# A change to a kernel

A Trainium2 kernel in Tile. Each change is traced through the code before it is run; then its result is given, and at the end why.

## The inputs

From the reference program:

~~~python
D_MODEL = 1024
BATCH = 1
SEQ = 1024
DEPTH = 2
N_EVEN = (DEPTH + 1) // 2
N_ODD = DEPTH // 2
DN_ALPHA = (2.0 * DEPTH) ** 0.25
DN_BETA = (8.0 * DEPTH) ** -0.25
RNN_WIDTH = D_MODEL // 2
RNN_HEADS = 8
RNN_HEAD_DIM = RNN_WIDTH // RNN_HEADS
CONV_WIDTH = 4
RG_C = 8.0
MLA_HEADS = 8
MLA_NOPE = 64
MLA_ROPE = 32
MLA_V = 64
MLA_Q_RANK = D_MODEL // 4
MLA_KV_RANK = D_MODEL // 8
MLA_WIDTH = MLA_HEADS * MLA_V
ROPE_THETA = 10000.0
Q_BLOCK = 128
AB_WIDTH = RNN_WIDTH + MLA_WIDTH
AB_IN = RNN_WIDTH + AB_WIDTH + MLA_Q_RANK + MLA_KV_RANK + MLA_ROPE
SSD_INNER = 2 * D_MODEL
SSD_HEAD_DIM = 64
SSD_HEADS = SSD_INNER // SSD_HEAD_DIM
SSD_GROUPS = 4
SSD_STATE = 128
SSD_CHUNK = 128
SSD_CONV_DIM = SSD_INNER + 2 * SSD_GROUPS * SSD_STATE
SSD_IN = SSD_INNER + SSD_CONV_DIM + SSD_HEADS
DEPTH_2 = 1
MIX_WIDTH = D_MODEL
ATTN_WIDTH = MIX_WIDTH // 2
SSM_WIDTH = MIX_WIDTH - ATTN_WIDTH
HEAD_DIM = 64
N_HEADS = ATTN_WIDTH // HEAD_DIM
BLOCK = 128
SSM_GROUP = 16
D_FF = 2816
def setup_inputs(seed=0):
    out = dict(first_inputs(seed))
    for name, value in second_inputs(seed + 1).items():
        if name != "x":
            out[name + "_2"] = value
    return out
def setup_inputs(seed=0):
    import zlib
    import numpy as np
    out = dict(_drawn_inputs(seed))
    spreads = {}
    factors = {'ab_conv_b': 2.693,
     'ab_gate_a_b': 8.0,
     'ab_gate_x_b': 8.0,
     'mla_q_norm': 8.0,
     'mla_kv_norm': 8.0,
     'ssd_conv_b': 4.148,
     'a_re_2': 200.0,
     'b_glu_2': 23.167,
     'ffn2_post_g_2': 3.542,
     'a_im_2': 33.296,
     'log_dt_2': 37.944,
     'b_re_2': 45.32,
     'b_im_2': 46.936,
     'c_re_2': 45.472,
     'c_im_2': 46.256}
    for name, (base, spread) in spreads.items():
        noise = np.random.default_rng([zlib.crc32(name.encode()), seed]).standard_normal(out[name].shape)
        drawn = base * np.exp(spread * noise) if base else spread * noise
        out[name] = __import__('jax').numpy.asarray(drawn.astype(out[name].dtype))
    for name, factor in factors.items():
        out[name] = (out[name] * factor).astype(out[name].dtype)
    return out
~~~

## The kernel

This version passes the check below. Parts that the changes do not touch are left out, as marked.

~~~python
import math
from contextlib import ExitStack, contextmanager
import numpy as np
import concourse.bass as bass
import concourse.tile as tile
from concourse import mybir
from concourse._compat import with_exitstack
from concourse.masks import make_identity
F32 = mybir.dt.float32
F32R = mybir.dt.float32r
I32 = mybir.dt.int32
AF = mybir.ActivationFunctionType
ALU = mybir.AluOpType
AX = mybir.AxisListType
P = 128
T = 1024
D = 1024
NT = T // P
NK = D // P
NEG = -1.0e30
SQRT2 = math.sqrt(2.0)
_PK = {}
_pk_n = 0
def _col(name, n):
    global _pk_n
    _PK[name] = (_pk_n, n)
    _pk_n += n
for _n, _c in (
    ("a_conv_w", 16), ("a_conv_b", 4), ("ga_b", 4), ("gx_b", 4), ("lam", 4), ("qn", 2), ("kvn", 1),
    ("s_conv_w", 96), ("s_conv_b", 24), ("s_small", 3), ("s_norm", 16), ("b_glu", 4),
    ("r_freq", 1), ("r_ph", 1), ("r_pb", 1), ("r_sgn", 1), ("s5_sgn", 1),
# ... lines 32 to 35 left out
def _pools(ctx, tc):
    K = Ctx()
    K.tc = tc
    K.nc = tc.nc
    K.pe, K.sp = mybir.EngineType.PE, mybir.EngineType.SP
    mk = lambda n, b, **kw: ctx.enter_context(tc.tile_pool(name=n, bufs=b, **kw))
    K.cp = mk("cst", 1)
    K.px = mk("px", 4)
    K.pp = mk("pp", 4)
    K.pq = mk("pq", 4)
    K.pr = mk("pr", 2)
    K.ps = mk("ps", 2)
    K.pl = mk("pl", 3)
    K.pwst = mk("pwst", 2)
    K.pwh = mk("pwh", 4)
    K.pwl = mk("pwl", 4)
    K.pt = mk("pt", 2)
    K.pA = mk("psA", 2, space=bass.MemoryType.PSUM)
    K.pB = mk("psB", 4, space=bass.MemoryType.PSUM)
    K.pd = mk("dr", 1, space=bass.MemoryType.DRAM)
    K.n = 0
    def nm(p):
        K.n += 1
        return f"{p}{K.n}"
    K.nm = nm
    K.X = lambda dt=F32R: K.px.tile([P, 4, 1024], dt, tag="x", name=nm("x"))
    K.P2 = lambda dt=F32: K.pp.tile([P, 2, 1024], dt, tag="p", name=nm("p"))
    K.Q2 = lambda dt=F32: K.pq.tile([P, 2, 1024], dt, tag="q", name=nm("q"))
    K.R2 = lambda dt=F32: K.pr.tile([P, 2, 1024], dt, tag="r", name=nm("r"))
    K.S = lambda dt=F32: K.ps.tile([P, 1024], dt, tag="s", name=nm("s"))
    K.L = lambda dt=F32: K.pl.tile([P, 1024], dt, tag="l", name=nm("l"))
    K.A = lambda: K.pA.tile([P, 1024], F32, tag="a", name=nm("pa"))
    K.B = lambda: K.pB.tile([P, 512], F32, tag="b", name=nm("pb"))
    K.DR = lambda shape, dt=F32: K.pd.tile(shape, dt, tag=nm("dt"), name=nm("d"))
    def small(cols, tag, dt=F32, bufs=2):
        return K.pt.tile([P, cols], dt, tag=tag, name=nm(tag), bufs=bufs)
    K.small = small
    return K
def anchor(K):
    for i in reversed(K.nc.cur_bb.bb.instructions):
        if i.engine == K.pe:
            return i
    return None
@contextmanager
def deferred(K, after):
    traced = K.nc.cur_bb.bb.instructions
    last = traced[-1]
    yield
    if after is None:
        return
    for i in reversed(K.nc.cur_bb.bb.instructions):
        if i is last:
            break
        if i.engine == K.sp or type(i).__name__ == "InstMemset":
            K.tc.add_manual_dep(i, after.name, mybir.DependencyInfo(
                mybir.DependencyClass.NoSync, mybir.DependencyReason.DATA), reason="deferred")
def split(K, hi, lo, src):
    K.nc.scalar.activation(hi, src, AF.Copy)
    K.nc.vector.tensor_tensor(lo, src, hi.bitcast(F32), ALU.subtract)
def wload(K, src, a, b):
    n = a * b
    st = K.pwst.tile([P, 1024], F32, tag="wst", name=K.nm("wst"))
    hi = K.pwh.tile([P, 1024], F32R, tag="whi", name=K.nm("whi"))
    lo = K.pwl.tile([P, 1024], F32R, tag="wlo", name=K.nm("wlo"))
    K.nc.sync.dma_start(st[:, :n].rearrange("p (a b) -> p a b", a=a), src)
    split(K, hi[:, :n], lo[:, :n], st[:, :n])
    v = lambda t: t[:, :n].rearrange("p (a b) -> p a b", a=a)
    return v(hi), v(lo)
def kp(ap):
    return ap.rearrange("(k p) c -> p k c", p=P)
def proj_list(K, ps, terms):
    n = len(terms)
    for k, (wh, wl, xh, xl) in enumerate(terms):
        for m, (w, x) in enumerate(((wh, xh), (wh, xl), (wl, xh))):
            for h in (0, 512):
                K.nc.tensor.matmul(ps[:, h:h + 512], w, x[:, h:h + 512],
                                   start=k == 0 and m == 0, stop=k == n - 1 and m == 2)
def proj_fm(K, ps, w, xt, nk=NK):
    proj_list(K, ps, [(w[0][:, k, :], w[1][:, k, :], xt("h", k), xt("l", k)) for k in range(nk)])
def transpose_tokens(K, xn, i, XT):
    for g in range(2):
        b = K.B()
        for q in range(4):
            K.nc.tensor.transpose(b[:, q * P:(q + 1) * P], xn[:, (4 * g + q) * P:(4 * g + q + 1) * P], K.ident)
        bv = b.rearrange("p (q t) -> p q t", q=4)
        hi = XT["h"][g][:, :, i * P:(i + 1) * P]
        lo = XT["l"][g][:, :, i * P:(i + 1) * P]
        split(K, hi, lo, bv)
def new_xt(K):
    XT = {"h": [K.X(), K.X()], "l": [K.X(), K.X()]}
    get = lambda s, k: XT[s][k // 4][:, k % 4, :]
    return XT, get
def col(K, name, j=0, n=1, p0=0, p1=P):
    c0, _ = _PK[name]
    return K.pk[p0:p1, c0 + j:c0 + j + n]
def exp_poly(K, out, x, r, k, ki):
    nc = K.nc
    big = 12582912.0
    nc.vector.tensor_scalar(r, x, -87.0, 87.0, ALU.max, ALU.min)
    nc.vector.tensor_scalar(k, r, 1.4426950408889634, big, ALU.mult, ALU.add)
    nc.vector.tensor_scalar(k, k, big, None, ALU.subtract)
    nc.vector.scalar_tensor_tensor(r, k, -0.693359375, r, ALU.mult, ALU.add)
    nc.vector.scalar_tensor_tensor(r, k, 2.12194440e-4, r, ALU.mult, ALU.add)
    nc.vector.tensor_scalar(ki, k, 127.0, 8388608.0, ALU.add, ALU.mult)
    nc.vector.tensor_scalar(k, r, 1.0 / 5040, None, ALU.mult)
    for n in (720, 120, 24, 6, 2, 1):
        nc.vector.scalar_tensor_tensor(k, k, 1.0 / n, r, ALU.add, ALU.mult)
    nc.vector.scalar_tensor_tensor(out, k, 1.0, ki.bitcast(F32), ALU.add, ALU.mult)
def softplus(K, out, x, e, s, q, ki):
    nc = K.nc
    nc.vector.tensor_scalar(e, x, -1.0, None, ALU.mult)
    nc.vector.tensor_tensor(e, e, x, ALU.min)
    exp_poly(K, e, e, s, q, ki)
    nc.vector.tensor_scalar(s, e, 2.0, None, ALU.add)
    nc.vector.reciprocal(s, s)
    nc.vector.tensor_tensor(s, s, e, ALU.mult)
    nc.vector.tensor_tensor(q, s, s, ALU.mult)
    nc.vector.tensor_scalar(e, q, 2.0 / 17, None, ALU.mult)
    for n in (15, 13, 11, 9, 7, 5, 3):
        nc.vector.scalar_tensor_tensor(e, e, 2.0 / n, q, ALU.add, ALU.mult)
    nc.vector.scalar_tensor_tensor(e, e, 2.0, s, ALU.add, ALU.mult)
    nc.vector.scalar_tensor_tensor(out, x, 0.0, e, ALU.max, ALU.add)
def rsqrt_col(K, out, v, n, scale, eps, mul=1.0):
    nc = K.nc
    t = K.small(3 * n, f"rs{n}")
    a, b, c = (t[:, j * n:(j + 1) * n] for j in range(3))
    nc.vector.tensor_scalar(a, v, scale, eps, ALU.mult, ALU.add)
    nc.scalar.activation(b, a, AF.Sqrt)
    nc.vector.reciprocal(b, b)
    nc.vector.tensor_tensor(c, b, b, ALU.mult)
    nc.vector.tensor_tensor(c, c, a, ALU.mult)
    nc.vector.tensor_scalar(c, c, -0.5, 1.5, ALU.mult, ALU.add)
    nc.vector.scalar_tensor_tensor(out, b, mul, c, ALU.mult, ALU.mult)
def sin_tables(K, pos, cos, sin, ang, n):
    nc = K.nc
    nc.sync.dma_start(n.bitcast(I32), pos.to_broadcast([P, T]))
    nc.vector.tensor_copy(ang, n.bitcast(I32))
    nc.vector.tensor_scalar(ang, ang, col(K, "r_freq"), None, ALU.mult)
    for out, ph, sgn in ((cos, 0.25, 1.0), (sin, 0.0, col(K, "r_sgn"))):
        turns_sin(K, out, ang, n, ph, sgn)
_C1 = 6.28125
_C2 = float((np.float32(2 * math.pi - _C1).view(np.uint32) & np.uint32(0xFFFFF000)).view(np.float32))
_C3 = 2 * math.pi - _C1 - _C2
def reduce_2pi(K, out, ang, n, ph):
    nc = K.nc
    big = 12582912.0
    nc.vector.tensor_scalar(n, ang, 1.0 / (2 * math.pi), ph, ALU.mult, ALU.add)
    nc.vector.tensor_scalar(n, n, big, None, ALU.add)
    nc.vector.tensor_scalar(n, n, big, None, ALU.subtract)
    nc.vector.scalar_tensor_tensor(out, n, -_C1, ang, ALU.mult, ALU.add)
    nc.vector.scalar_tensor_tensor(out, n, -_C2, out, ALU.mult, ALU.add)
    nc.vector.scalar_tensor_tensor(out, n, -_C3, out, ALU.mult, ALU.add)
    if ph:
        nc.vector.tensor_scalar(out, out, 2 * math.pi * ph, None, ALU.add)
    nc.vector.tensor_scalar(out, out, 3.1415925, -3.1415925, ALU.min, ALU.max)
def turns_sin(K, out, ang, n, ph, sgn):
    reduce_2pi(K, out, ang, n, ph)
    K.nc.scalar.activation(out, out, AF.Sin, scale=sgn)
def conv4(K, out, src, wname, j, nm, bname):
    nc = K.nc
    w = lambda k: col(K, wname, k * nm + j)
    nc.scalar.activation(out, src, AF.Identity, bias=col(K, bname, j), scale=w(3))
    for s in (1, 2, 3):
        nc.vector.scalar_tensor_tensor(out[:, s:], src[:, :T - s], w(3 - s), out[:, s:], ALU.mult, ALU.add)
def attention(K, qb_passes, table, scale, vt, out, p0, ring, chunks):
    nc = K.nc
    st = K.small(24, "ast", bufs=3)
    low, tot, rec = (st[:, 8 * n:8 * n + 8] for n in range(3))
    for j in range(4):
        n = 2 * j + 2
        sm = []
        a = None
        for u in range(2):
            qb = 2 * j + u
            kend = (qb + 1) * P
            if j > 1 or u == 0:
                a = K.A()
            av = a if j > 1 else a[:, 512 * u:512 * u + 512]
            ps = qb_passes(qb)
            for h in range(0, kend, 512):
                e = min(kend, h + 512)
                for m, (lt, rt) in enumerate(ps):
                    nc.tensor.matmul(av[:, h:e], lt, rt[:, h:e], start=m == 0, stop=m == len(ps) - 1)
            s = ring(kend)
            sm.append(s)
            off = 896 - P * qb
            nc.vector.tensor_tensor_reduce(
                s, av[:, :kend], table[:, off:off + kend], -scale, 3.0e38, ALU.add, ALU.min, low[:, qb:qb + 1])
            nc.scalar.activation(s, s, AF.Exp, bias=low[:, qb:qb + 1], scale=-1.0, accum_out=tot[:, qb:qb + 1])
        o = K.B()
        for k0 in range(0, n, 2):
            blocks = [(k, u) for k in (k0, k0 + 1) for u in range(2) if k <= 2 * j + u]
            w = len(blocks) * P
            b = K.B()
            for c, (k, u) in enumerate(blocks):
                nc.tensor.transpose(b[:, c * P:(c + 1) * P], sm[u][:, k * P:(k + 1) * P], K.ident)
            ph, pl = chunks()
            split(K, ph[:, :w], pl[:, :w], b[:, :w])
            for k in (k0, k0 + 1):
                c0, c1 = (256 * (k - k0), min(256 * (k - k0) + 256, w))
                for m, pp in enumerate((ph, pl)):
                    nc.tensor.matmul(o[:, 256 - (c1 - c0):256], vt(k), pp[:, c0:c1],
                                     start=k == 0 and m == 0, stop=k == n - 1 and m == 1)
        oj = out[:, 256 * j:256 * j + 256]
        nc.scalar.activation(oj, o[64:128, 0:256], AF.Copy)
        nc.vector.tensor_tensor(oj, o[0:64, 0:256], oj, ALU.add)
        if j % 2:
            h = j // 2
            nc.vector.reciprocal(rec[:, 4 * h:4 * h + 4], tot[:, 4 * h:4 * h + 4])
            b = K.B()
            for q in range(4):
                nc.tensor.transpose(b[:, q * P:(q + 1) * P], rec[:, 4 * h + q:4 * h + q + 1].to_broadcast([P, P]), K.ident)
            oh = out[:, 512 * h:512 * h + 512]
            nc.vector.tensor_tensor(oh, oh, b[p0:p0 + 64], ALU.mult)
def layer_a(K, I, XT, get):
    nc = K.nc
    for i in range(NT):
        x = K.L()
        nc.sync.dma_start(x, I["x"][i * P:(i + 1) * P, :])
        transpose_tokens(K, x, i, XT)
    cs, tmp = K.R2(), K.R2()
    sin_tables(K, I["pos"], cs[:, 0, :], cs[:, 1, :], tmp[:, 0, :], tmp[:, 1, :])
    lam = K.small(24, "lam", bufs=1)
    lx = lambda j: lam[:, 4 * j:4 * j + 4]
    nc.vector.tensor_scalar(lx(0), col(K, "lam", 0, 4), -1.0, None, ALU.mult)
    softplus(K, lx(1), lx(0), lx(2), lx(3), lx(4), lx(5).bitcast(I32))
    nc.vector.tensor_scalar(lx(1), lx(1), 4.0, None, ALU.mult)
    ydram = K.DR([8, P, T])
    gdram = [K.DR([P, T]) for _ in range(4)]
    w_in = kp(I["w_in"])
    wg = K.R2()[:, 0, :]
    nc.sync.dma_start(wg, I["w_gate"])
    wgv = wg.rearrange("p (a b) -> p a b", a=8)
    def rnn(m):
        a = K.A()
        proj_fm(K, a, wload(K, w_in[:, :, m * P:(m + 1) * P], NK, P), get)
        pa, pb = K.P2(), K.P2()
        xc, t, i, s = pa[:, 0, :], pa[:, 1, :], pb[:, 0, :], pb[:, 1, :]
        conv4(K, xc, a, "a_conv_w", m, 4, "a_conv_b")
        for dst, w, b in ((t, m, "ga_b"), (i, 4 + m, "gx_b")):
            g = K.A()
            for h in range(2):
                nc.tensor.matmul(g[:, h * 512:h * 512 + 512], wgv[:, w, :], xc[:, h * 512:h * 512 + 512], start=True, stop=True)
            nc.scalar.activation(dst, g, AF.Sigmoid, bias=col(K, b, m))
        nc.scalar.activation(t, t, AF.Tanh, scale=lam[:, 4 + m:5 + m])
        nc.vector.tensor_tensor(i, i, xc, ALU.mult)
        nc.scalar.activation(s, t, AF.Sqrt)
        nc.vector.tensor_scalar(xc, t, 1.0, None, ALU.add)
        nc.vector.reciprocal(xc, xc)
        nc.vector.tensor_tensor(s, s, xc, ALU.mult)
        nc.vector.scalar_tensor_tensor(i, i, 2.0, s, ALU.mult, ALU.mult)
        nc.vector.tensor_scalar(xc, xc, 2.0, -1.0, ALU.mult, ALU.add)
        nc.vector.tensor_tensor_scan(s, xc, i, 0.0, ALU.mult, ALU.add)
        return s
    rst = {}
    def low(c0, nt, name, scale):
        raws = []
        rq = K.Q2()
        ssq = K.B()
        for m in range(nt):
            a = K.A()
            proj_fm(K, a, wload(K, w_in[:, :, c0 + m * P:c0 + (m + 1) * P], NK, P), get)
            raw, sq = rq[:, m, :], K.S()
            nc.scalar.activation(raw, a, AF.Copy)
            nc.scalar.activation(sq, a, AF.Square)
            for i in range(NT):
                nc.tensor.matmul(ssq[:, m * 8 + i:m * 8 + i + 1], sq[:, i * P:(i + 1) * P], K.ones, start=True, stop=True)
            raws.append(raw)
        r = K.small(8, "rst" + name, bufs=1)
        v = K.small(8, "rsv" + name, bufs=1)
        nc.vector.tensor_copy(v, ssq[:, 0:8])
        for m in range(1, nt):
            nc.vector.tensor_tensor(v, v, ssq[:, m * 8:m * 8 + 8], ALU.add)
        rsqrt_col(K, r, v, 8, scale, 1e-6)
        outs = [K.Q2(F32R) for _ in range(nt)]
        for h in range(2):
            b = K.B()
            for q in range(4):
                nc.tensor.matmul(b[:, q * P:(q + 1) * P], r[:, 4 * h + q:4 * h + q + 1].to_broadcast([P, P]), K.ident, start=True, stop=True)
            for m in range(nt):
                rw = raws[m][:, h * 512:h * 512 + 512]
                nc.vector.scalar_tensor_tensor(rw, rw, col(K, name, m), b, ALU.mult, ALU.mult)
                split(K, outs[m][:, 0, h * 512:h * 512 + 512], outs[m][:, 1, h * 512:h * 512 + 512], rw)
        return outs
    hs = [rnn(0)]
    hs.append(rnn(1))
    cq = low(1536, 2, "qn", 1.0 / 256)
    hs.append(rnn(2))
    ckv = low(1792, 1, "kvn", 1.0 / 128)
    hs.append(rnn(3))
    kr = K.A()
    proj_fm(K, kr, wload(K, kp(I["w_rope"]), NK, P), get)
    kr_d = spill_pair(K)
    krf, krt = K.S(), K.S()
    nc.vector.tensor_tensor(krf[0:32], kr[0:32], cs[0:32, 0, :], ALU.mult)
    nc.vector.tensor_tensor(krt[0:32], kr[32:64], cs[32:64, 1, :], ALU.mult)
    nc.vector.tensor_tensor(krf[0:32], krf[0:32], krt[0:32], ALU.add)
    krl = K.L(F32R)
    krh = K.L(F32R)
    split(K, krh[0:32], krl[0:32], krf[0:32])
    nc.sync.dma_start(kr_d[0][0:32, :], krh[0:32].bitcast(F32))
    nc.sync.dma_start(kr_d[1][0:32, :], krl[0:32].bitcast(F32))
    for m in range(8):
        a = K.A()
        proj_fm(K, a, wload(K, w_in[:, :, 512 + m * P:512 + (m + 1) * P], NK, P), get)
        sg = K.S()
        nc.scalar.activation(sg, a, AF.Silu)
        if m < 4:
            nc.vector.tensor_tensor(sg, sg, hs[m], ALU.mult)
            nc.sync.dma_start(ydram[m], sg)
        else:
            nc.sync.dma_start(gdram[m - 4], sg)
    wq = [wload(K, I["w_q"][k * P:(k + 1) * P, :].unsqueeze(1), 1, 1024) for k in range(2)]
    wkv = wload(K, I["w_kv"].unsqueeze(1), 1, 1024)
    def qproj(c0):
        a = K.A()
        proj_list(K, a, [(wq[k][0][:, 0, c0:c0 + P], wq[k][1][:, 0, c0:c0 + P], cq[k][:, 0, :], cq[k][:, 1, :]) for k in range(2)])
        return a
# ... lines 354 to 368 left out
    V = lambda i: vt[i // 2][:, i % 2, :].rearrange("p (h d) -> p h d", h=8)
# ... lines 370 to 379 left out
    K.heads = []
    for p in range(4):
        yp = K.Q2()
        for u in range(2):
# ... lines 384 to 386 left out
            for z in range(2):
                for n in range(2):
                    d = st[:, 2 * z + n, :].bitcast(F32)
                    nc.sync.dma_start(d[0:64], qk_d[p][n][z][64 * u:64 * u + 64, :])
                    rs = qr_d[hd // 4][z][32 * (hd % 4):32 * (hd % 4) + 32, :] if n == 0 else kr_d[z][0:32, :]
                    nc.sync.dma_start(d[64:96], rs)
            Qh, Kh, Ql, Kl = (st[0:96, j, :] for j in range(4))
            def passes(qb):
                q = slice(qb * P, (qb + 1) * P)
                return [(Qh[:, q], Kh), (Qh[:, q], Kl), (Ql[:, q], Kh)]
# ... lines 397 to 402 left out
    def __init__(self, K, n):
        self.t = [K.X(F32) for _ in range(n)]
        self.v = [t.rearrange("p a b -> p (a b)") for t in self.t]
        self.i, self.c = 0, 0
    def __call__(self, n):
        if self.c + n > 4096:
            self.i, self.c = (self.i + 1) % len(self.t), 0
        c, self.c = self.c, self.c + n
        return self.v[self.i][:, c:c + n]
class Chunks:
    def __init__(self, K):
        self.t = [K.P2(F32R) for _ in range(4)]
        self.n = 0
    def __call__(self):
        self.n += 1
        t = self.t[self.n // 2 % 4][:, self.n % 2, :]
        return t[:, 0:512], t[:, 512:1024]
def spill_pair(K):
    return [K.DR([P, T]) for _ in range(2)]
def stash(K, src, dram, rows=P):
    hi, lo = K.L(F32R), K.L(F32R)
    split(K, hi[:rows], lo[:rows], src)
    K.nc.sync.dma_start(dram[0][:rows, :], hi[:rows].bitcast(F32))
    K.nc.sync.dma_start(dram[1][:rows, :], lo[:rows].bitcast(F32))
def layernorm(K, z, g, b):
    nc = K.nc
    t = K.small(16, "lnt", bufs=3)
    for h in range(2):
        nc.vector.bn_stats(t[:, 6 * h:6 * h + 6], z[:, 512 * h:512 * h + 512])
    nc.vector.bn_aggr(t[:, 12:14], t[:, 0:12].rearrange("p (a b) -> p a b", a=2))
    rsqrt_col(K, t[:, 14:15], t[:, 13:14], 1, 1.0, 1e-5)
    nc.vector.scalar_tensor_tensor(t[:, 15:16], t[:, 12:13], -1.0, t[:, 14:15], ALU.mult, ALU.mult)
    nc.scalar.activation(z, z, AF.Identity, bias=t[:, 15:16], scale=t[:, 14:15])
    nc.vector.tensor_tensor(z, z, g, ALU.mult)
    nc.gpsimd.tensor_tensor(z, z, b, ALU.add)
def out_tile(K, ps, w, yv, n):
    for k in range(n):
        yh, yl = yv(k)
        for m, (l, r) in enumerate(((yh, w[k][0]), (yh, w[k][1]), (yl, w[k][0]))):
            for h in (0, 512):
                K.nc.tensor.matmul(ps[:, h:h + 512], l, r[:, h:h + 512],
                                   start=k == 0 and m == 0, stop=k == n - 1 and m == 2)
def out_half(K, ps, w, y, h):
    n = len(y)
    for k in range(n):
        for m, (l, r) in enumerate(((y[k][0], w[k][0]), (y[k][0], w[k][1]), (y[k][1], w[k][0]))):
            K.nc.tensor.matmul(ps, l, r[:, h:h + 512], start=k == 0 and m == 0, stop=k == n - 1 and m == 2)
def stream_rows(K, dram, k0, i):
    st = K.L()
    K.nc.sync.dma_start(st[:, 0:512].rearrange("p (k t) -> p k t", k=4),
                        dram[k0:k0 + 4, :, i * P:(i + 1) * P].rearrange("k p t -> p k t"))
    y = K.S(F32R)
    split(K, y[:, 0:512], y[:, 512:1024], st[:, 0:512])
    return [(y[:, k * P:(k + 1) * P], y[:, 512 + k * P:512 + (k + 1) * P]) for k in range(4)]
def rows_of(w_out, k):
    return w_out[k * P:(k + 1) * P, :].unsqueeze(1)
def wrow(K, w_out, k):
    h, l = wload(K, rows_of(w_out, k), 1, 1024)
    return h[:, 0, :], l[:, 0, :]
def layer_a_out(K, I, ydram, x1, XT):
# ... lines 463 to 481 left out
    with deferred(K, an[-1]):
        nc.sync.dma_start(g, I["ab_ln_g"].to_broadcast([P, D]))
        nc.sync.dma_start(b, I["ab_ln_b"].to_broadcast([P, D]))
    an = an[-2:]
    for i in range(NT):
# ... lines 487 to 498 left out
def setup(K, I):
    nc = K.nc
    K.ident = K.cp.tile([P, P], F32, tag="ident", name="ident")
    make_identity(nc, K.ident)
    K.ones = K.cp.tile([P, 1], F32, tag="ones", name="ones")
    nc.vector.memset(K.ones, 1.0)
    K.pk = K.cp.tile([P, _pk_n], F32, tag="pk", name="pk")
    nc.sync.dma_start(K.pk, I["pk"])
def ssd_layer(K, I, XT, get, x1, yd):
# ... lines 508 to 510 left out
    sf = sc.rearrange("p a b -> p (a b)")
    dtT, csT, w2T, ecs, cdb = (sf[:, 256 * j:256 * j + 256] for j in range(5))
    tri = sf[:, 1280:1408]
    dsk = sf[:, 1408:1440]
# ... lines 515 to 517 left out
    nc.sync.dma_start(sel, I["sel"])
    nc.sync.dma_start(dsk, I["s_d"].to_broadcast([P, 32]))
    a = K.A()
    proj_fm(K, a, wload(K, kp(I["s_w_dt"]), NK, P), get)
# ... lines 522 to 524 left out
    for j in range(4):
        nc.scalar.activation(cs[32 * j:32 * j + 32], a[32 * j:32 * j + 32, 256 * j:256 * j + 256], AF.Identity,
                             bias=col(K, "s_small", 0)[32 * j:32 * j + 32])
    softplus(K, dt, cs, e, s, q, ki.bitcast(I32))
    an = K.small(8, "an", bufs=1)
    exp_poly(K, an[:, 0:1], col(K, "s_small", 1), an[:, 1:2], an[:, 2:3], an[:, 3:4].bitcast(I32))
    nc.vector.tensor_scalar(e, dt, an[:, 0:1], -1.0, ALU.mult, ALU.mult)
    nc.vector.memset(on, 1.0)
# ... lines 533 to 538 left out
    for c in range(2):
        sl = slice(128 * c, 128 * c + 128)
        nc.scalar.activation(w2[:, sl], cs[:, sl], AF.Exp, bias=cs[:, 128 * c + 127:128 * c + 128], scale=-1.0)
    nc.vector.tensor_tensor(w2, w2, dt, ALU.mult)
    b, b2 = K.B(), K.B()
# ... lines 544 to 547 left out
        nc.tensor.transpose(b2[:, 128 * c:128 * c + 128], w2[:, sl], K.ident)
    nc.vector.tensor_copy(sf[:, 0:512], b)
    nc.vector.tensor_copy(w2T, b2[:, 0:256])
    nc.tensor.matmul(b2[:, 256:512], sel, csT, start=True, stop=True)
    nc.scalar.activation(ecs, csT, AF.Exp)
    nc.scalar.activation(cdb, b2[:, 256:512], AF.Exp)
    def proj(g):
        bc = K.Q2()
        for j, (c0, cj) in enumerate(((4096 + g * P, 16 + g), (4608 + g * P, 20 + g))):
            a = K.A()
            proj_fm(K, a, wload(K, w_in[:, :, c0:c0 + P], NK, P), get)
            conv4(K, bc[:, j, :], a, "s_conv_w", cj, 24, "s_conv_b")
            nc.scalar.activation(bc[:, j, :], bc[:, j, :], AF.Silu)
        xs = [K.P2().rearrange("p a (b c) -> p (a b) c", b=2) for _ in range(2)]
        for m in range(4):
            a = K.A()
            c0 = 2048 + g * 512 + m * P
            proj_fm(K, a, wload(K, w_in[:, :, c0:c0 + P], NK, P), get)
            f = K.L()
            conv4(K, f, a, "s_conv_w", 4 * g + m, 24, "s_conv_b")
            nc.scalar.activation(f, f, AF.Silu)
            for h in range(2):
                b = K.B()
                for q in range(4):
                    nc.tensor.transpose(b[:, q * P:(q + 1) * P], f[:, (4 * h + q) * P:(4 * h + q + 1) * P], K.ident)
                nc.scalar.activation(xs[h][:, :, m * P:(m + 1) * P], b.rearrange("p (q t) -> p q t", q=4), AF.Copy)
        sz = [K.Q2().rearrange("p a (b c) -> p (a b) c", b=2) for _ in range(2)]
        for hf in range(2):
            c0 = g * 512 + hf * 256
            w = [wload(K, w_in[:, 4 * k:4 * k + 4, c0:c0 + 256], 4, 256) for k in range(2)]
            for h in range(2):
                a = K.A()
                for q in range(4):
                    o = a[:, q * 256:q * 256 + 256]
                    tk = slice((4 * h + q) * P, (4 * h + q + 1) * P)
                    for k in range(NK):
                        wh, wl = (w[k // 4][m][:, k % 4, :] for m in range(2))
                        xh, xl = get("h", k)[:, tk], get("l", k)[:, tk]
                        nc.tensor.matmul(o, xh, wh, start=k == 0, stop=False)
                        nc.tensor.matmul(o, xh, wl, start=False, stop=False)
                        nc.tensor.matmul(o, xl, wh, start=False, stop=k == NK - 1)
                nc.scalar.activation(sz[h][:, :, hf * 256:hf * 256 + 256], a.rearrange("p (q c) -> p q c", q=4), AF.Silu)
        return bc, xs, sz
    def scan(g, bc, xs, sz):
        hv = lambda t: t.rearrange("p (h d) -> p h d", h=8)
        for c in range(8):
            k0 = (c % 2) * 128 + (c // 2) * 32 + 8 * g
            per_head = lambda t, n: t[:, k0:k0 + 8].unsqueeze(2).to_broadcast([P, 8, n])
            Bc, Cc = bc[:, 0, c * P:(c + 1) * P], bc[:, 1, c * P:(c + 1) * P]
            X = xs[c // 4][:, c % 4, :]
            rf = K.R2().rearrange("p a b -> p (a b)")
            m, xdt, xw = rf[:, 0:1024], rf[:, 1024:1536], rf[:, 1536:2048]
            ys = K.S()
            y, cbm, bt = ys[:, 0:512], ys[:, 512:640], ys[:, 640:768]
            mv = m.rearrange("p (h l) -> p h l", h=8)
            nc.sync.dma_start(mv, cs_d[8 * g:8 * g + 8, c * P:(c + 1) * P].partition_broadcast(P))
            b = K.B()
            nc.tensor.matmul(b[:, 0:128], Bc, Cc, start=True, stop=True)
            nc.tensor.transpose(b[:, 128:256], Bc, K.ident)
            nc.vector.tensor_tensor(cbm, b[:, 0:128], tri, ALU.mult)
            nc.scalar.activation(bt, b[:, 128:256], AF.Copy)
            nc.vector.tensor_tensor(mv, mv, per_head(csT, P), ALU.subtract)
            nc.vector.tensor_scalar(m, m, 0.0, None, ALU.min)
            nc.scalar.activation(m, m, AF.Exp)
            nc.vector.tensor_tensor(mv, mv, cbm.unsqueeze(1).to_broadcast([P, 8, P]), ALU.mult)
            nc.vector.tensor_tensor(hv(xdt), hv(X), per_head(dtT, 64), ALU.mult)
            nc.vector.tensor_tensor(hv(xw), hv(X), per_head(w2T, 64), ALU.mult)
            nc.gpsimd.tensor_tensor(hv(y), hv(X), dsk[:, 8 * g:8 * g + 8].unsqueeze(2).to_broadcast([P, 8, 64]), ALU.mult)
            yo = K.B()
            for h in range(8):
                nc.tensor.matmul(yo[:, 64 * h:64 * h + 64], mv[:, h, :], xdt[:, 64 * h:64 * h + 64], start=True, stop=True)
            nc.vector.tensor_tensor(y, yo, y, ALU.add)
            if c:
                yp = K.B()
                nc.tensor.matmul(yp, Cc, prev, start=True, stop=True)
                nc.vector.tensor_tensor(hv(xdt), hv(yp), per_head(ecs, 64), ALU.mult)
                nc.vector.tensor_tensor(y, y, xdt, ALU.add)
            if c < 7:
                st = K.B()
                nc.tensor.matmul(st, bt, xw, start=True, stop=True)
                if c:
                    nc.vector.tensor_tensor(hv(prev), hv(prev), per_head(cdb, 64), ALU.mult)
                    nc.vector.tensor_tensor(prev, prev, st, ALU.add)
                else:
                    nc.vector.tensor_copy(prev, st)
            nc.vector.tensor_tensor(y, y, sz[c // 4][:, c % 4, :], ALU.mult)
            t = K.small(2, "yss", bufs=3)
            nc.scalar.activation(xw, y, AF.Square, accum_out=t[:, 0:1])
            rsqrt_col(K, t[:, 1:2], t[:, 0:1], 1, 1.0 / 512, 1e-6)
            nc.vector.tensor_scalar(y, y, t[:, 1:2], None, ALU.mult)
            yt = K.B()
            for q in range(4):
                nc.tensor.transpose(yt[:, q * P:(q + 1) * P], y[:, q * P:(q + 1) * P], K.ident)
            nc.scalar.activation(xdt, yt, AF.Copy)
            nc.sync.dma_start(yd[4 * g:4 * g + 4, :, c * P:(c + 1) * P].rearrange("m p t -> p m t"),
                              xdt.rearrange("p (m t) -> p m t", m=4))
    ops = proj(0)
    for g in range(4):
        K.scan3 = anchor(K)
        scan(g, *ops)
        if g < 3:
            ops = proj(g + 1)
def ssd_out(K, I, yd, x1, x2, XT, pre_g):
    nc = K.nc
    w_out = I["s_w_out"]
    zd = K.DR([T, D])
    def wsplit(h, l, st, k):
        g = col(K, "s_norm", k)
        nc.scalar.activation(h, st, AF.Copy, scale=g)
        nc.vector.scalar_tensor_tensor(l, st, g, h.bitcast(F32), ALU.mult, ALU.subtract)
    def wring(k):
        st = K.pwst.tile([P, 1024], F32, tag="wst", name=K.nm("wst"))
        hi = K.pwh.tile([P, 1024], F32R, tag="whi", name=K.nm("whi"))
        lo = K.pwl.tile([P, 1024], F32R, tag="wlo", name=K.nm("wlo"))
        nc.sync.dma_start(st, w_out[k * P:(k + 1) * P, :])
        wsplit(hi, lo, st, k)
        return hi, lo
    w = {k: wring(k) for k in range(4)}
    xw = [K.X() for _ in range(4)]
    for k in range(4, 12):
        st = K.pwst.tile([P, 1024], F32, tag="wst", name=K.nm("wst"))
        nc.sync.dma_start(st, w_out[k * P:(k + 1) * P, :])
        h, l = xw[k // 4 - 1][:, k % 4, :], xw[1 + k // 4][:, k % 4, :]
        wsplit(h, l, st, k)
        w[k] = (h, l)
    an = [K.scan3] * 2
    for i in range(NT):
        yv = []
        with deferred(K, an[i]):
            for g in range(3):
                yv += stream_rows(K, yd, 4 * g, i)
            x = K.L()
            nc.sync.dma_start(x, x1[i * P:(i + 1) * P, :])
        a = K.A()
        out_tile(K, a, w, lambda k: yv[k], 12)
        an.append(anchor(K))
        nc.vector.scalar_tensor_tensor(x, x, SQRT2, a, ALU.mult, ALU.add)
        nc.sync.dma_start(zd[i * P:(i + 1) * P, :], x)
    w = [wring(k) for k in range(12, 16)]
    q1, q2 = K.Q2(), K.Q2()
    g, b, pg = q1[:, 0, :], q1[:, 1, :], q2[:, 0, :]
    with deferred(K, an[-4]):
        for r, v in ((g, I["ssd_ln_g"]), (b, I["ssd_ln_b"]), (pg, pre_g)):
            nc.sync.dma_start(r, v.to_broadcast([P, D]))
    an = an[-2:]
    for i in range(NT):
        with deferred(K, an[i]):
            yv = stream_rows(K, yd, 12, i)
            zl = K.L()
            nc.sync.dma_start(zl, zd[i * P:(i + 1) * P, :])
        a = K.A()
# ... lines 699 to 706 left out
def pre_norm(K, x, sq, pg, i, XT):
    t = K.small(2, "pns", bufs=3)
    K.nc.scalar.activation(sq, x, AF.Square, accum_out=t[:, 0:1])
    rsqrt_col(K, t[:, 1:2], t[:, 0:1], 1, 1.0 / D, 1e-6)
    K.nc.vector.scalar_tensor_tensor(sq, x, t[:, 1:2], pg, ALU.mult, ALU.mult)
    transpose_tokens(K, sq, i, XT)
def post_norm(K, y, x, sq, pg, mul):
    t = K.small(2, "pon", bufs=3)
    K.nc.scalar.activation(sq, y, AF.Square, accum_out=t[:, 0:1])
    rsqrt_col(K, t[:, 1:2], t[:, 0:1], 1, 1.0 / D, 1e-6, mul)
    K.nc.vector.scalar_tensor_tensor(y, y, t[:, 1:2], pg, ALU.mult, ALU.mult)
    K.nc.vector.tensor_tensor(x, x, y, ALU.add)
N_HID = 22
def ffn(K, w_in, w_out, get, xin, post_g, next_g, done):
# ... lines 721 to 723 left out
    with deferred(K, anchor(K)):
        nc.sync.dma_start(rows[:, 0, :], post_g.to_broadcast([P, D]))
        if next_g is not None:
            nc.sync.dma_start(rows[:, 1, :], next_g.to_broadcast([P, D]))
    scr = []
    acc = [K.P2() for _ in range(4)]
    blocks = [[2 * j, 2 * j + 1] for j in range(9)] + [[18, 19, 20, 21]]
    hid = {}
    def hidden(t):
        ga = K.A()
        proj_fm(K, ga, wload(K, w_in[:, :, t * P:(t + 1) * P], NK, P), get)
        up = K.A()
        proj_fm(K, up, wload(K, w_in[:, :, 2816 + t * P:2816 + (t + 1) * P], NK, P), get)
        s = K.S()
        nc.scalar.activation(s, ga, AF.Silu)
        nc.vector.tensor_tensor(s, s, up, ALU.mult)
        h = K.Q2(F32R)
        split(K, h[:, 0, :], h[:, 1, :], s)
        hid[t] = h
    def project(b, blk):
        w = []
        for t in blk:
            h, l = wload(K, w_out[t * P:(t + 1) * P, :].unsqueeze(1), 1, 1024)
            w.append((h[:, 0, :], l[:, 0, :]))
        last_ = b == len(blocks) - 1
        an = [anchor(K)] * 2
        for i in range(NT):
# ... lines 751 to 758 left out
            if b == 0:
                nc.scalar.activation(y, a, AF.Copy)
            else:
                nc.vector.tensor_tensor(y, y, a, ALU.add)
            an.append(anchor(K))
            if last_:
                if i == 1:
                    scr.append(K.R2())
                s = scr[0][:, i // 2 % 2, :] if i % 2 else K.S()
                post_norm(K, y, x, s, rows[:, 0, :], 0.5)
                done(i, x, s, rows[:, 1, :])
# ... lines 770 to 778 left out
def s5_prep(K, I):
    nc = K.nc
    V = nc.vector
    R = K.R2().rearrange("p a b -> p (a b)")
# ... lines 783 to 787 left out
    K.rho = K.cp.tile([P, 32], F32, tag="rho", name="rho")
    nc.sync.dma_start(nr, I["steps"].to_broadcast([P, P]))
    nc.sync.dma_start(eye, I["eye16"])
    nc.sync.dma_start(dsk, I["s5_d"])
# ... lines 792 to 794 left out
    nc.sync.dma_start(t[:, 0:96], I["s5_a"])
    ki = c(6).bitcast(I32)
    exp_poly(K, dt, c(2), c(4), c(5), ki)
    V.tensor_tensor(x, are, dt, ALU.mult)
# ... lines 799 to 808 left out
    V.scalar_tensor_tensor(cm1, sn, -2.0, sn, ALU.mult, ALU.mult)
    nc.scalar.activation(th, x, AF.Tanh, scale=0.5)
    V.scalar_tensor_tensor(th, mag, 1.0, th, ALU.add, ALU.mult)
    V.memset(Ar(0), 1.0)
# ... lines 813 to 819 left out
    V.tensor_tensor(rec, rec, c(4), ALU.add)
    V.reciprocal(rec, rec)
    cr, ci, crs, cis, cin = (c(j) for j in range(20, 25))
    V.tensor_tensor(cr, nre, are, ALU.mult)
# ... lines 824 to 827 left out
    V.tensor_tensor(c(4), nre, aim, ALU.mult)
    V.tensor_tensor(ci, ci, c(4), ALU.subtract)
    V.tensor_tensor(ci, ci, rec, ALU.mult)
    sgn = col(K, "s5_sgn")
# ... lines 832 to 834 left out
    for k in range(2, 9):
        V.tensor_tensor(Ar(k), Ar(k - 1), Ar(1), ALU.mult)
        V.tensor_tensor(c(4), Ai(k - 1), Ai(1), ALU.mult)
        V.tensor_tensor(Ar(k), Ar(k), c(4), ALU.subtract)
        V.tensor_tensor(Ai(k), Ar(k - 1), Ai(1), ALU.mult)
        V.tensor_tensor(c(4), Ai(k - 1), Ar(1), ALU.mult)
        V.tensor_tensor(Ai(k), Ai(k), c(4), ALU.add)
    gc = lambda a: a.rearrange("p (g c) -> p g c", c=16)
    g16 = lambda a: a.unsqueeze(2).to_broadcast([P, 32, 16])
    bt = K.Q2()
    bs, tmp = bt[:, 0, :], bt[:, 1, :]
# ... lines 846 to 851 left out
    K.s5 = {n: K.DR([4, P, 1024]) for n in ("w1", "g", "tp", "cos", "sin")}
    O = K.s5
# ... lines 854 to 858 left out
    for blk in range(4):
# ... lines 860 to 862 left out
        for k in range(8):
            A_ = lambda f: f(7 - k)[:, 8 * blk:8 * blk + 8].unsqueeze(2).to_broadcast([P, 8, 16])
# ... lines 865 to 882 left out
        for k in range(8):
            A_ = lambda f: f(k + 1)[:, 8 * blk:8 * blk + 8].unsqueeze(2).to_broadcast([P, 8, 16])
            V.tensor_tensor(gv[:, :, k, :], c1, A_(Ar), ALU.mult)
            V.tensor_tensor(tt, c2, A_(Ai), ALU.mult)
            V.tensor_tensor(gv[:, :, k, :], gv[:, :, k, :], tt, ALU.subtract)
        nc.sync.dma_start(O["g"][blk], gt)
        kt = wt[:, 0, :]
# ... lines 890 to 898 left out
        dd = cc[0:16, 512:640].rearrange("p (g c) -> p g c", g=8)
        V.tensor_tensor(dd, eye.unsqueeze(1).to_broadcast([16, 8, 16]), dsk[:, 8 * blk:8 * blk + 8].unsqueeze(2).to_broadcast([16, 8, 16]), ALU.mult)
        V.tensor_tensor(kv[:, :, 0, :], kv[:, :, 0, :], dd, ALU.add)
        for s in range(8):
# ... lines 903 to 906 left out
        an, n, o = ano[:, 0, :], ano[:, 1, :], wt[:, 1, :]
        V.tensor_tensor(an.rearrange("p (g n) -> p g n", g=8), nr.unsqueeze(1).to_broadcast([P, 8, P]),
                        ph[:, 8 * blk:8 * blk + 8].unsqueeze(2).to_broadcast([P, 8, P]), ALU.mult)
        turns_sin(K, o, an, n, 0.25, 1.0)
        nc.sync.dma_start(O["cos"][blk], o)
        turns_sin(K, an, an, n, 0.0, 1.0)
        nc.sync.dma_start(O["sin"][blk], an)
def s5_block(K, blk, U):
    nc = K.nc
    V = nc.vector
    O = K.s5
# ... lines 918 to 921 left out
    for h in range(2):
        b = K.B()
        for q in range(4):
            g = 4 * h + q
            nc.tensor.transpose(b[:, q * P:(q + 1) * P], U[:, g * P:(g + 1) * P], K.ident)
        nc.scalar.activation(ut[:, 512 * h:512 * h + 512], b, AF.Copy)
    G = [slice(g * P, (g + 1) * P) for g in range(8)]
    top, bot = slice(0, 64), slice(64, 128)
    for h in range(2):
# ... lines 931 to 934 left out
        H = slice(512 * h, 512 * h + 512)
# ... lines 936 to 938 left out
    V.tensor_tensor(t1[top], t1[top], t2[top], ALU.add)
    V.tensor_tensor(t1[bot], t1[bot], t2[bot], ALU.subtract)
    g3 = lambda a: a.rearrange("p (g n) -> p g n", g=8)
    nc.scalar.activation(g3(t2), K.rho[:, 8 * blk:8 * blk + 8].unsqueeze(2).to_broadcast([P, 8, P]), AF.Copy)
    V.memset(g3(t2)[:, :, 0:1], 0.0)
    V.tensor_tensor_scan(t1, t2, t1, 0.0, ALU.mult, ALU.add)
# ... lines 945 to 947 left out
    xp = sin
    V.tensor_tensor(g3(xp)[top, :, 1:], g3(t2)[top, :, :-1], g3(w1)[top, :, :-1], ALU.subtract)
    V.tensor_tensor(g3(xp)[bot, :, 1:], g3(t2)[bot, :, :-1], g3(w1)[bot, :, :-1], ALU.add)
    V.memset(g3(xp)[:, :, 0:1], 0.0)
# ... lines 952 to 959 left out
def mix_layer(K, I, get, ydram):
# ... lines 961 to 963 left out
    U = [ub[b // 2][:, b % 2, :] for b in range(4)]
    for hf in range(2):
        w = [wload(K, w_in[:, 4 * k:4 * k + 4, 1536 + hf * 256:1792 + hf * 256], 4, 256) for k in range(2)]
        for h in range(2):
# ... lines 968 to 978 left out
            for b in range(2):
                ov = U[2 * hf + b].rearrange("p (g s c) -> p s g c", g=8, s=8)[:, 4 * h:4 * h + 4]
                for q in range(4):
                    nc.scalar.activation(ov[:, q], av[:, q, b], AF.Copy)
    for b in range(4):
        s5_block(K, b, U[b])
# ... lines 985 to 990 left out
    V = lambda i: vt[i // 2][:, i % 2, :].rearrange("p (h d) -> p h d", h=8)
# ... lines 992 to 1031 left out
    K.heads = []
    for p in range(4):
        yp = K.R2()
        for u in range(2):
            st = K.X()
            tb = K.L()
            K.heads.append(anchor(K))
            with deferred(K, K.heads[-2] if len(K.heads) > 1 else K.heads[-1]):
                nc.sync.dma_start(tb, I["dil"][2 * p + u])
            r = slice(64 * u, 64 * u + 64)
# ... lines 1042 to 1044 left out
            def passes(qb):
                q = st[:, 0, qb * P:(qb + 1) * P]
                return [(q, st[:, 1, :]), (q, st[:, 2, :])]
# ... lines 1048 to 1050 left out
def mix_out(K, I, ydram, x3, x4, XT, pre_g):
# ... lines 1052 to 1056 left out
    for i in range(NT):
# ... lines 1058 to 1060 left out
        for h in (0, 512):
            b = K.B()
            out_half(K, b, w, yv, h)
            nc.scalar.activation(x[:, h:h + 512], b, AF.Copy)
        an.append(anchor(K))
        nc.sync.dma_start(zd[i * P:(i + 1) * P, :], x)
    w = [wrow(K, w_out, k) for k in range(4)]
    rows = K.R2()
    with deferred(K, an[-1]):
        nc.sync.dma_start(rows[:, 0, :], I["mix_post_g"].to_broadcast([P, D]))
        nc.sync.dma_start(rows[:, 1, :], pre_g.to_broadcast([P, D]))
    an = an[-2:]
    for i in range(NT):
# ... lines 1074 to 1086 left out
def _fm(a, n):
    return np.asarray(a, np.float32).reshape(n, P).T
def layout(v):
# ... lines 1090 to 1130 left out
    o["s5_a"] = np.concatenate(
        [two(v["a_re_2"][0]), two(v["a_im_2"][0]), np.tile(v["log_dt_2"][0][None, :], (P, 1))], axis=1)
# ... lines 1133 to 1145 left out
    def put(name, a):
        c0, n = _PK[name]
        pk[:a.shape[0], c0:c0 + n] = a
# ... lines 1149 to 1151 left out
    put("gx_b", _fm(v["ab_gate_x_b"][0], 4))
    put("lam", _fm(v["ab_lambda"][0], 4))
    put("qn", _fm(v["mla_q_norm"][0], 2))
    put("kvn", _fm(v["mla_kv_norm"][0], 1))
# ... lines 1156 to 1158 left out
    put("s_small", np.stack([np.tile(v[n][0], 4) for n in ("ssd_dt_bias", "ssd_a_log", "ssd_d")], axis=1))
# ... lines 1160 to 1168 left out
    def __init__(self, K):
        self.K, self.XT = K, None
    def __getitem__(self, s):
        if self.XT is None:
            self.XT, self.get = new_xt(self.K)
        return self.XT[s]
@with_exitstack
def tile_two_blocks(ctx, tc, I, out):
    K = _pools(ctx, tc)
# ... lines 1178 to 1182 left out
    XT = _Late(K)
# ... lines 1184 to 1186 left out
    XT = _Late(K)
# ... lines 1188 to 1191 left out
    def done(i, x, scr, pg):
        nc.sync.dma_start(x3[i * P:(i + 1) * P, :], x)
        pre_norm(K, x, scr, pg, i, XT2)
# ... lines 1195 to 1197 left out
    XT = _Late(K)
    mix_out(K, I, ydram, x3, x4, XT, I["ffn2_pre_g"])
    def last(i, x, scr, pg):
        nc.sync.dma_start(out[0, i * P:(i + 1) * P, :], x)
    ffn(K, I["ffn2_w_in"], I["ffn2_w_out"], XT.get, x4, I["ffn2_post_g"], None, last)
_OUTS = [((1, 1024, 1024), "float32")]
def kernel(**inputs):
# ... lines 1205 to 1208 left out
    for name, a in layout(inputs).items():
        arrays[f"in_{name}_dram"] = a
        args[name] = nc.dram_tensor(f"in_{name}_dram", a.shape, mybir.dt.from_np(a.dtype), kind="ExternalInput").ap()
    outs = []
    for i, (shape, dtype) in enumerate(_OUTS):
        dt = mybir.dt.from_np(np.dtype(dtype))
        outs.append(nc.dram_tensor(f"out_{i}_dram", shape, dt, kind="ExternalOutput").ap())
# ... lines 1216 to 1220 left out
~~~

## The check

Each version is built for the chip and then run in the instruction-level simulator with its race detector on. The run must end, and the outputs must be finite and agree with the reference within bounds. A version can fail by a data race, a semaphore race, a deadlock, NaN or inf, wrong values, a read of memory that it has not written, or a refusal by the build. The simulator fills memory that was never written with NaN and refuses most reads of bytes that still belong to an earlier tile. Tile gives a tile its slot at its first write; tiles of one tag take their slots in the order in which the code first writes them, while other ready work may be reordered; a deadlock over slots is found when the kernel is built. The race detector takes semaphore waits and drains, with what follows from them, as order. Queue order serves between TensorE's matmuls and transposes, except in the row-tile case below; on another engine it does not order a compute instruction's write after an earlier compute instruction's read, whatever the distance. It also counts as data races, when nothing orders them, two engines on one PSUM bank and 32-partition quadrant, reads included; two matmuls from different row tiles of one tiling mode into one bank and quadrant; and two Pool instructions in which different Q7 cores both read or both write the same 16 partitions, the cores being counted from each operand's start partition. A wait on an engine's compute instruction covers its earlier compute instructions. Most reads of SBUF or PSUM bytes last written under another tensor's name are refused, padding included.

## Change 1, to the kernel above

~~~diff
--- before.py
+++ after.py
@@ -156,16 +156,22 @@
     nc.vector.scalar_tensor_tensor(e, e, 2.0, s, ALU.add, ALU.mult)
     nc.vector.scalar_tensor_tensor(out, x, 0.0, e, ALU.max, ALU.add)
 def rsqrt_col(K, out, v, n, scale, eps, mul=1.0):
-    nc = K.nc
+    V = K.nc.vector
     t = K.small(3 * n, f"rs{n}")
-    a, b, c = (t[:, j * n:(j + 1) * n] for j in range(3))
-    nc.vector.tensor_scalar(a, v, scale, eps, ALU.mult, ALU.add)
-    nc.scalar.activation(b, a, AF.Sqrt)
-    nc.vector.reciprocal(b, b)
-    nc.vector.tensor_tensor(c, b, b, ALU.mult)
-    nc.vector.tensor_tensor(c, c, a, ALU.mult)
-    nc.vector.tensor_scalar(c, c, -0.5, 1.5, ALU.mult, ALU.add)
-    nc.vector.scalar_tensor_tensor(out, b, mul, c, ALU.mult, ALU.mult)
+    a, y, c = (t[:, j * n:(j + 1) * n] for j in range(3))
+    V.tensor_scalar(a, v, scale, eps, ALU.mult, ALU.add)
+    V.tensor_scalar(y.bitcast(I32), a.bitcast(I32), -0.5, 1597463007.0, ALU.mult, ALU.add)
+    V.tensor_scalar(a, a, -0.5, None, ALU.mult)
+    for step in range(3):
+        if n == 1:
+            V.scalar_tensor_tensor(c, y, a, y, ALU.mult, ALU.mult)
+        else:
+            V.tensor_tensor(c, y, y, ALU.mult)
+            V.tensor_tensor(c, c, a, ALU.mult)
+        last = step == 2
+        V.scalar_tensor_tensor(out if last and mul == 1.0 else y, c, 1.5, y, ALU.add, ALU.mult)
+    if mul != 1.0:
+        V.tensor_scalar(out, y, mul, None, ALU.mult)
 def sin_tables(K, pos, cos, sin, ang, n):
     nc = K.nc
     nc.sync.dma_start(n.bitcast(I32), pos.to_broadcast([P, T]))
@@ -260,6 +266,7 @@
     nc.vector.tensor_scalar(lx(0), col(K, "lam", 0, 4), -1.0, None, ALU.mult)
     softplus(K, lx(1), lx(0), lx(2), lx(3), lx(4), lx(5).bitcast(I32))
     nc.vector.tensor_scalar(lx(1), lx(1), 4.0, None, ALU.mult)
+    nc.vector.tensor_scalar(lx(2), lx(1), -2.0, None, ALU.mult)
     ydram = K.DR([8, P, T])
     gdram = [K.DR([P, T]) for _ in range(4)]
     w_in = kp(I["w_in"])
@@ -277,14 +284,14 @@
             for h in range(2):
                 nc.tensor.matmul(g[:, h * 512:h * 512 + 512], wgv[:, w, :], xc[:, h * 512:h * 512 + 512], start=True, stop=True)
             nc.scalar.activation(dst, g, AF.Sigmoid, bias=col(K, b, m))
+        nc.vector.tensor_tensor(i, i, xc, ALU.mult)
+        nc.scalar.activation(xc, t, AF.Exp, scale=lam[:, 8 + m:9 + m])
         nc.scalar.activation(t, t, AF.Tanh, scale=lam[:, 4 + m:5 + m])
-        nc.vector.tensor_tensor(i, i, xc, ALU.mult)
         nc.scalar.activation(s, t, AF.Sqrt)
-        nc.vector.tensor_scalar(xc, t, 1.0, None, ALU.add)
-        nc.vector.reciprocal(xc, xc)
-        nc.vector.tensor_tensor(s, s, xc, ALU.mult)
-        nc.vector.scalar_tensor_tensor(i, i, 2.0, s, ALU.mult, ALU.mult)
-        nc.vector.tensor_scalar(xc, xc, 2.0, -1.0, ALU.mult, ALU.add)
+        nc.vector.scalar_tensor_tensor(s, xc, 1.0, s, ALU.add, ALU.mult)
+        nc.vector.tensor_tensor(i, i, s, ALU.mult)
+        nc.vector.scalar_tensor_tensor(xc, xc, 1.0, t, ALU.add, ALU.mult)
+        nc.vector.tensor_scalar(xc, xc, -1.0, 1.0, ALU.mult, ALU.add)
         nc.vector.tensor_tensor_scan(s, xc, i, 0.0, ALU.mult, ALU.add)
         return s
     rst = {}
@@ -606,12 +613,11 @@
             nc.tensor.transpose(b[:, 128:256], Bc, K.ident)
             nc.vector.tensor_tensor(cbm, b[:, 0:128], tri, ALU.mult)
             nc.scalar.activation(bt, b[:, 128:256], AF.Copy)
-            nc.vector.tensor_tensor(mv, mv, per_head(csT, P), ALU.subtract)
-            nc.vector.tensor_scalar(m, m, 0.0, None, ALU.min)
+            nc.gpsimd.tensor_tensor(mv, mv, per_head(csT, P), ALU.subtract)
             nc.scalar.activation(m, m, AF.Exp)
-            nc.vector.tensor_tensor(mv, mv, cbm.unsqueeze(1).to_broadcast([P, 8, P]), ALU.mult)
+            nc.vector.scalar_tensor_tensor(mv, mv, 1.0, cbm.unsqueeze(1).to_broadcast([P, 8, P]), ALU.min, ALU.mult)
             nc.vector.tensor_tensor(hv(xdt), hv(X), per_head(dtT, 64), ALU.mult)
-            nc.vector.tensor_tensor(hv(xw), hv(X), per_head(w2T, 64), ALU.mult)
+            nc.gpsimd.tensor_tensor(hv(xw), hv(X), per_head(w2T, 64), ALU.mult)
             nc.gpsimd.tensor_tensor(hv(y), hv(X), dsk[:, 8 * g:8 * g + 8].unsqueeze(2).to_broadcast([P, 8, 64]), ALU.mult)
             yo = K.B()
             for h in range(8):
@@ -634,7 +640,7 @@
             t = K.small(2, "yss", bufs=3)
             nc.scalar.activation(xw, y, AF.Square, accum_out=t[:, 0:1])
             rsqrt_col(K, t[:, 1:2], t[:, 0:1], 1, 1.0 / 512, 1e-6)
-            nc.vector.tensor_scalar(y, y, t[:, 1:2], None, ALU.mult)
+            nc.scalar.activation(y, y, AF.Copy, scale=t[:, 1:2])
             yt = K.B()
             for q in range(4):
                 nc.tensor.transpose(yt[:, q * P:(q + 1) * P], y[:, q * P:(q + 1) * P], K.ident)
~~~

### Trace

1. The diff in order, without judgement.
   - `rsqrt_col`: ScalarE Sqrt and reciprocal become a bit-pattern seed plus three Newton steps on VectorE. Same tag `rs{n}`, same `3 * n` columns.
   - `layer_a`: one new write, `lx(2)`, columns 8..11 of `lam`.
   - `rnn`: gate arithmetic rewritten over `xc, t, i, s`, with a ScalarE Exp scaled by `lam[:, 8 + m:9 + m]`.
   - `scan`: the subtraction into `mv` moves to Pool. The clamp at 0 before the Exp goes, and a `min` with 1.0 enters the product with `cbm`. The `xw` product moves to Pool.
   - `scan` tail: the scaling of `y` moves to ScalarE.

2. `rsqrt_col` seed: `V.tensor_scalar(y.bitcast(I32), a.bitcast(I32), -0.5, 1597463007.0, ...)`. Is a float immediate on an int32 stream sound? The Trainium skill (VectorE page) states that compute is FP32 internally and integer operands are converted, exact only below 2^24. The bits of `a` are near 10^9, so conversion rounds by at most 32 to 64 units, as does the result. That is about 1e-5 relative on a seed already off by 3.4%. With a = 1.0 the bits are 1065353216; half negated plus the constant is 1064786399, a float near 0.966. The seed is good.

3. Newton steps: `a` becomes -0.5a, `c = y*a*y`, `y = (c + 1.5) * y`. The error goes 3.4e-2, 1.8e-3, 5e-6, then to fp32 rounding. For n == 1, `a` is a `[P, 1]` scalar; for n == 8 the two-instruction form is used. With `mul` 0.5 (`post_norm`), the last step writes `y` and `V.tensor_scalar(out, y, mul, ...)` finishes. With `mul` 1.0 the last step writes `out`. Every column is written before it is read: `a` first, `y` by the seed, `c` inside step 0. Inputs are a mean square or variance plus eps, positive and normal. In `layernorm`, `out` is column 14 and `v` column 13 of another tile, so nothing is overwritten early.

4. `lx(2)`: is it live scratch? `softplus` used it as `e`, and its last read of `e` produces `out`. The new write comes later in program order on the same tile, so Tile orders it. It holds -2·(4·softplus) = -8·softplus, and `lam[:, 8 + m:9 + m]` selects exactly its column m for m = 0..3.

5. `rnn` algebra. Let u = 4·sp·r. The old code had t = tanh(u), a = 2/(1+t) - 1 = exp(-2u), and gain 2·sqrt(t)/(1+t). The new `xc` = exp(-2u) = a. Then `s` = (a+1)·sqrt(t) = sqrt((1-a)(1+a)), the same gain. `xc` = (a+1)·t = 1-a, and `-1.0, 1.0` gives a. The values agree, and the Exp error enters the final a only times t, so it is small where a is near 1. The exponent is not positive, so no overflow here.

6. `rnn` order. Does the Exp overwrite `xc` before its users are done? `tensor_tensor(i, i, xc, ALU.mult)` was moved above the Exp, and both gate matmuls are also earlier. Exp reads `t` before the in-place Tanh replaces it. All these are tile accesses that Tile tracks across engines. The scale pointer matches the form of the neighbouring Tanh.

7. `scan`, Pool operands. `mv` is a view of an R2 tile in SBUF. `csT`, `w2T` are slices of `sf`, whose other slice `dsk` is a DMA destination, and DMA cannot reach PSUM; so SBUF. `X` is from a P2 tile. No Pool operand is in PSUM. `hv(X)` and `per_head` yield `[P, 8, 64]`, and `mv` `[P, 8, 128]`, matching `csT` columns k0..k0+7. Trip g=0, c=0 has k0 = 0; g=3, c=7 has k0 = 128+96+24 = 248, ending at 256.

8. Pool neighbours: subtraction into `m`, product into `xw`, product into `y`. Can different Q7 cores meet on 16 partitions? Every operand starts at partition 0 and spans 128, so core k handles partitions 16k..16k+15 in each. The outputs are disjoint columns or different tiles. Readers on ScalarE and TensorE (`Exp` on `m`, the matmul on `xw`) get Tile waits. The later Square into `xw` is a tracked write after the matmul's read; for c = 7 there is no state matmul, and it follows the Pool write as a tracked dependency.

9. `y` scaling: `activation(y, y, AF.Copy, scale=t[:, 1:2])`. `wsplit` in the printed code already uses Copy with a column scale. In place, unit step, SBUF. The transposes that follow wait on ScalarE through the tile.

10. The removed clamp. `m` on partition s, column l, holds cs[l] - cs[s]. `e = dt * an * -1` with `an` = exp(a_log) makes cs a falling cumulative sum, as `w2` (bias at column 127, scale -1) also requires. For l ≥ s the difference is not positive. For l < s, entries that `tri` masks through `cbm`, it is positive, up to the sum of dt·A over 127 steps.

11. How large is that? The Exp now receives it unclamped: `nc.scalar.activation(m, m, AF.Exp)`. Fp32 exp overflows above 88.7, so an average dt·A of 0.70 per step suffices. The draws of `ssd_dt_bias` and `ssd_a_log` are not printed. With both at zero, softplus(0) = 0.693 gives 88.0 before any spread, and the curvature of softplus lifts the mean beyond that. With the common draw of A from 1 to 16 and dt up to 0.1, some heads reach 128·0.1·10 = 128. Across 32 heads and 8 chunks an overflow is likely, at l = 0 and s = 127 first.

12. What follows an inf? `scalar_tensor_tensor(mv, mv, 1.0, cbm..., ALU.min, ALU.mult)` takes min(inf, 1) = 1, then times the masked `cbm` of 0, giving 0. So the output is repaired and its value is right: min(exp(x), 1) equals exp(min(x, 0)). No NaN arises, since the inf is never multiplied. The inf does stand in `m`, though, as the result of the ScalarE instruction. The check's failures include an inf met on the way, and the old `min` with 0.0 before the Exp kept that from happening.

13. Lines left out in `ssd_layer` (the cumulative scan's set-up and `cs_d`) do not change the sign of cs. `layout` and the draws decide the magnitude and are partly unseen.

14. Weighing. The rewritten rsqrt and gate code hold in value, order and operand legality, and the Pool moves are ordered and land on matching cores. No new tile or slot was added, so no deadlock is expected. The one weak place is the unclamped Exp in `scan`, whose overflow is probable from typical dt and A and is masked only afterwards. The forecast is an inf on the way at that activation. A pass remains well possible if the sums stay below 88 or if only the output is judged, where the `ALU.min` line would close it.

Verdict before the run: it produces NaN or inf (chance of passing: 42 in 100).

### Result

The version produced NaN or inf.

~~~text
NonfiniteError: dt.float32@r681_5194_set:[[2048, 128], [1, 1024]]_acted has 322 nonfinite elements, 0.24566650390625%
~~~

## Trying a fix

Step 11 found this fault. The message's `[[2048, 128], [1, 1024]]` fits `m`, the first 1024 columns of a 2048-wide `K.R2()` row, and `acted` fits its Exp; 322 entries are nonfinite. The repair must bound `m` before that instruction.

~~~diff
--- before.py
+++ after.py
@@ -615,4 +615,5 @@
             nc.scalar.activation(bt, b[:, 128:256], AF.Copy)
             nc.gpsimd.tensor_tensor(mv, mv, per_head(csT, P), ALU.subtract)
+            nc.vector.tensor_scalar(m, m, 0.0, None, ALU.min)
             nc.scalar.activation(m, m, AF.Exp)
             nc.vector.scalar_tensor_tensor(mv, mv, 1.0, cbm.unsqueeze(1).to_broadcast([P, 8, P]), ALU.min, ALU.mult)
~~~

The clamp leaves unmasked entries alone and turns every masked positive difference into 0, so the Exp yields at most about 1 and cannot overflow. The later `min` with 1.0 becomes harmless. The in-place VectorE write waits for the Pool subtraction through the tile and adds no slot. The remaining risk is a value error or race elsewhere in the change that this stop hid, such as the rsqrt seed; steps 2 to 9 make that unlikely. Chance of passing: 90 in 100.

The patched version passed the check.

The run confirms that the clamp before the Exp removes the nonfinite entries and that nothing it hid fails; the patched version was not run on a chip. The patch cures the fault and adds no order beyond its own pass. It puts back the VectorE clamp that the change had dropped from `scan`, while the Pool moves stay. `ALU.min` with 1.0 is left nearly idle, so a plain product with `cbm` would serve. That unmasked entries are not positive rests on left-out lines that build `cs`.

## Why change 1 failed

The deciding rule comes from the check: the result of a ScalarE activation must be finite on the way too, so an inf in it fails even where a later line discards it. Before the change, `nc.vector.tensor_scalar(m, m, 0.0, None, ALU.min)` kept every argument of this Exp at or below 0.

On a chip (not run) the code would likely be unharmed: min(inf, 1) is 1, and `cbm` carries the mask. The Trainium skill (ScalarE page) gives +Inf→+Inf for exp; for a finite input that overflows, any result of 1 or more is cut to 1.

The trace in hindsight. Steps 10 to 12 decided it. One number is false: step 11 says "128·0.1·10 = 128", but from l = 0 to s = 127 there are 127 steps, as step 10 counts, so the product is 127, still above 88.7. Step 11's draws of dt and A were a guess, since they are not printed; the result settles that some sums pass the limit. It also settles what step 14 left open, whether only the output is judged. Step 12's zero in `cbm` and step 10's falling `cs` lean partly on left-out lines of `ssd_layer`. The patched version keeps the new `rsqrt_col`, the gate algebra, the Pool moves and the `min` with 1.0 and passes, which supports steps 2 to 9 in the simulator.

To carry over. When a clamp before an Exp is replaced by a `min` after it, bound the Exp's argument over the masked entries too: the result may be algebraically equal, yet the check refuses an inf in the intermediate tile.
